# A change to a kernel

A Trainium2 kernel in raw Bass. Each change is traced through the code before it is run; then its result is given, and at the end why.

## The inputs

From the reference program:

~~~python
D_MODEL = 1024
BATCH = 1
SEQ = 512
DEPTH = 2
HEAD_DIM = 64
N_GROUP_HEADS = 4
GROUP_WIDTH = N_GROUP_HEADS * HEAD_DIM
N_MIXERS = 4
MIX_WIDTH = N_MIXERS * GROUP_WIDTH
ROPE_THETA = 500000.0
ROPE_FRACTION = 4
RMS_EPS = 1e-6
MOBA_BLOCK = 256
MOBA_TOPK = 3
MOBA_Q_CHUNK = 16
RWKV_DECAY_LORA = 64
RWKV_A_LORA = 64
RWKV_GATE_LORA = 128
RWKV_LN_EPS = 64e-5
RWKV_SPLITS = [GROUP_WIDTH, RWKV_DECAY_LORA, GROUP_WIDTH, GROUP_WIDTH, RWKV_A_LORA, RWKV_GATE_LORA]
RWKV_WIDTH = sum(RWKV_SPLITS)
SGU_CHUNK = 128
DIFF_QK_DIM = HEAD_DIM // 2
DIFF_Q_BLOCK = 128
DIFF_SUBLN_EPS = 1e-5
A_COLS = 3 * GROUP_WIDTH
B_COLS = RWKV_WIDTH
C_COLS = 2 * GROUP_WIDTH
D_COLS = 3 * GROUP_WIDTH
IN_WIDTH = A_COLS + B_COLS + C_COLS + D_COLS
N_EXPERT_GROUPS = 4
EXPERTS_PER_GROUP = 8
N_EXPERTS = N_EXPERT_GROUPS * EXPERTS_PER_GROUP
EXPERT_TOPK = 2
EXPERT_FF = D_MODEL // 2
MOE_ROW_BLOCK = 128
kernel_name = 'hybrid_moba_rwkv7_sgu_diffattn_hmoe'
~~~

The reference program's inputs, by name, type and shape:

~~~text
x: float32 [1, 512, 1024]
norm1_g: float32 [2, 1024]
w_in: float32 [2, 1024, 3072]
rwkv_mu: float32 [2, 1024]
rwkv_w0: float32 [2, 256]
rwkv_w2: float32 [2, 64, 256]
rwkv_a0: float32 [2, 256]
rwkv_a2: float32 [2, 64, 256]
rwkv_g2: float32 [2, 128, 256]
rwkv_kk: float32 [2, 256]
rwkv_ka: float32 [2, 256]
rwkv_rk: float32 [2, 4, 64]
rwkv_ln_g: float32 [2, 256]
rwkv_ln_b: float32 [2, 256]
sgu_ln_g: float32 [2, 256]
sgu_ln_b: float32 [2, 256]
sgu_w: float32 [2, 4, 128, 128]
sgu_b: float32 [2, 4, 128]
diff_lq1: float32 [2, 32]
diff_lk1: float32 [2, 32]
diff_lq2: float32 [2, 32]
diff_lk2: float32 [2, 32]
diff_subln_g: float32 [2, 64]
w_out: float32 [2, 1024, 1024]
norm2_g: float32 [2, 1024]
router_group_w: float32 [2, 1024, 4]
router_group_b: float32 [2, 4]
router_expert_w: float32 [2, 1024, 32]
router_expert_b: float32 [2, 32]
moe_w_gate: float32 [2, 32, 1024, 512]
moe_w_up: float32 [2, 32, 1024, 512]
moe_w_down: float32 [2, 32, 512, 1024]
final_g: float32 [1024]
~~~

## The kernel

This version passes the check below. Parts that the changes do not touch are left out, as marked.

~~~python
import math
from contextlib import ExitStack
import concourse.bass as bass
from concourse import mybir
import numpy as np
F32 = mybir.dt.float32
I32 = mybir.dt.int32
U8 = mybir.dt.uint8
ALU = mybir.AluOpType
ACT = mybir.ActivationFunctionType
AX = mybir.AxisListType
P = 128
SEQ, D, DEPTH = 512, 1024, 2
NT = SEQ // P
KD = D // P
HEADS, HD, GW = 4, 64, 256
NE, GROUPS, EPG, FF = 32, 4, 8, 512
KF = FF // P
CAP = 64
NOV = (2 * SEQ - NE) // CAP
ROWS = (NE + NOV) * CAP
# ... lines 22 to 43 left out
def build(nc, x, w_in, w_out, pcol, prow, w2a2, g2, sguT, router, norm2_g, w_gate, w_up, w_down,
          final_g, cf, cm, out):
    ctx, of_layer = ExitStack(), ExitStack()
    with ctx:
        def sb(name, n, dt=F32):
            return ctx.enter_context(nc.sbuf_tensor(name, [P, n], dt))
        def view(t, lo, n, pat=None, **kw):
            v = t[:, lo:lo + n]
            return v.rearrange(pat, **kw) if pat else v
        sems = []
        def sem(name):
            sems.append(of_layer.enter_context(nc.semaphore(name)))
            return sems[-1]
        X = sb("X", NT * D)
        XNTb = sb("XNT", KD * SEQ)
        RING = sb("RING", 6 * 4096)
        TOK = sb("TOK", 4 * 2048)
        XSb = sb("XS", 8 * SEQ)
        SC = sb("SCAN", 4096)
        CFs = sb("CF", NCF)
        CMs = sb("CM", 14 * P, U8)
        PCs = sb("PCOL", NPC)
        PRs = sb("PROW", NPR)
        OMU = sb("OMU", 8)
        OKA = sb("OKA", 2)
        RT = sb("ROUTER", KD * NR)
        SM = sb("SMALL", 300)
        IDX = sb("IDX", 8, I32)
        WT = sb("WT", 8)
        OVI = sb("OVI", NOV + 1, I32)
        IOTA = sb("IOTA", CAP)
        PSALL = ctx.enter_context(nc.psum_tensor("banks", [P, 8 * BN], F32))
        PS = [PSALL[:, i * BN:(i + 1) * BN] for i in range(8)]
        def cst(name):
            lo, n = CF[name]
            return CFs[:, lo:lo + n]
        def pc(name, i):
            return PCs[:, PC[name][0] + i:PC[name][0] + i + 1]
        def pr(name):
            lo, n = PR[name]
            return PRs[:, lo:lo + n]
        X3 = X[:, :].rearrange("p (i d) -> p i d", i=NT)
        XNT = XNTb[:, :].rearrange("p (k t) -> p k t", k=KD)
        QKT = view(XNTb, 0, 2048, "p (j t) -> p j t", j=4)
        PB = view(XNTb, 2048, 2048, "p (b m t) -> p b m t", b=2, m=2)
        MT = view(XNTb, 0, 3072, "p (j t) -> p j t", j=6)
        SLOT = [RING[:, s * 4096:(s + 1) * 4096] for s in range(6)]
        SC0 = 3 * 4096
        XN = view(RING, SC0, 4096, "p (i d) -> p i d", i=NT)
        WORK = [view(RING, SC0 + 516 * i, 516) for i in range(7)]
        UB = view(RING, SC0, 4096, "p (u n) -> p u n", u=8)
        DB = view(RING, SC0 + 4096, 1024, "p (u n) -> p u n", u=8)
        EB = view(RING, SC0 + 5120, 1024, "p (u n) -> p u n", u=8)
        MB = view(RING, SC0 + 6144, 1024, "p (u n) -> p u n", u=8)
        FIN = [view(RING, SC0 + 6144 + 512 * i, 512) for i in range(2)]
        TT = view(RING, SC0 + 7168, 1536, "p (w m n) -> p w m n", w=3, m=4)
        ZB = view(RING, SC0 + 8704, 128)
        SA = view(RING, SC0 + 8832, 128)
        ST = view(RING, SC0 + 8960, 128)
        PT = view(RING, SC0 + 9088, 1024, "p (b t) -> p b t", b=2)
        Y = view(RING, SC0 + 10112, 1024, "p (c t) -> p c t", c=2)
        W2A2 = view(RING, SC0 + 11136, 256)
        G2 = view(RING, SC0 + 11392, 256)
        SGT = view(RING, SC0 + 11648, 512, "p (h t) -> p h t", h=HEADS)
        TK = [view(TOK, b * 2048, 2048, "p (i n) -> p i n", i=NT) for b in range(4)]
        QKV = {"A": TK[0], "D": TK[2]}
        BLOCK_TO = [TK[0], TK[1], TK[3], TK[2]]
        VAD, UV = TK[1], TK[3]
        XS = XSb[:, :].rearrange("p (g t) -> p g t", g=8)
# ... lines 113 to 119 stand in the diff
        XT = view(TOK, 6144, KD * P, "p (k s) -> p k s", k=KD)
        HS = view(XSb, 0, 256)
        HID = view(XSb, 256, 256)
        HT = view(XSb, 512, 256, "p (j s) -> p j s", j=2)
        YS = [view(XSb, 1280 + b * 512, 512) for b in range(2)]
        YG = [view(TOK, n * 1024, 1024) for n in range(8)]
        RW = view(XSb, 3328, 768)
        HOT = view(XSb, 2304, NT * P, "p (i s) -> p i s", i=NT)
        PICKS = view(XSb, 1024, (NT + 2) * NE)
        small_at = [0]
        def small(n):
            lo = small_at[0]
            small_at[0] += n
            assert small_at[0] <= 300
            return SM[:, lo:lo + n]
        ss1, rs1, ss2, rs2 = small(4), small(4), small(4), small(4)
        epend, enbeg, carry = small(8), small(8), small(8)
        nmx, sums, rsum = small(48), small(48), small(48)
        lamt, lamv = small(4), small(1)
        bnv, bns, srs = small(8), small(24), small(4)
        dss = small(16)
        xslots = nc.dram_tensor("x_slots", (ROWS, D), F32).ap()
        yslots = nc.dram_tensor("y_slots", (ROWS, D), F32).ap()
        xs_e = xslots.rearrange("(e s) d -> e s d", s=CAP)
        ys_e = yslots.rearrange("(e s) d -> e s d", s=CAP)
        def y_rows(e):
            return ys_e[bass.ds(e, 1)].rearrange("a s (n d) -> (a n) s d", n=2)
        xs_2 = xslots[0:NE * CAP].rearrange("(c s) d -> c s d", s=2 * CAP)
        wg_v = w_gate.rearrange("l e (p k) f -> (l e) p (k f)", p=P)
        wu_v = w_up.rearrange("l e (p k) f -> (l e) p (k f)", p=P)
        wd_v = w_down.rearrange("l e (k p) d -> (l e) p k d", p=P)
        const_in = ctx.enter_context(nc.semaphore("const_in"))
        x_in = ctx.enter_context(nc.semaphore("x_in"))
        first_norm = ctx.enter_context(nc.semaphore("first_norm"))
        slots_zeroed = ctx.enter_context(nc.semaphore("slots_zeroed"))
        zero_tile = ctx.enter_context(nc.semaphore("zero_tile"))
        scattered = ctx.enter_context(nc.semaphore("scattered"))
        y2_stored = [ctx.enter_context(nc.semaphore(f"y2_stored{h}")) for h in range(2)]
        gathered = [ctx.enter_context(nc.semaphore(f"gathered{n}")) for n in range(8)]
        with nc.Block() as block:
            @block.sync
            def _(sp):
                sp.dma_start(X3, x.rearrange("b (i p) d -> p (b i) d", p=P)).then_inc(x_in, 16)
                sp.dma_start(CFs[:, :], cf).then_inc(const_in, 16)
                sp.dma_start(SLOT[5][:, 0:14 * P], cm).then_inc(const_in, 16)
                sp.wait_ge(const_in, 32)
            @block.vector
            def _(dve):
                dve.wait_ge(const_in, 32)
                nc.vector.tensor_copy(CMs[:, :], SLOT[5][:, 0:14 * P])
                ones = CFs[:, CF["ones"][0]:CF["ones"][0] + CAP]
                nc.vector.tensor_tensor_scan(IOTA[:, :], ones, ones, -1.0, ALU.mult, ALU.add)
                dve.wait_ge(first_norm, 4)
                nc.vector.tensor_scalar(rs1, ss1, 1.0 / D, RMS_EPS, ALU.mult, ALU.add).then_inc(first_norm, 1)
                dve.wait_ge(first_norm, 6)
                nc.vector.reciprocal(rs1, rs1).then_inc(first_norm, 1)
            @block.scalar
            def _(act):
                act.wait_ge(x_in, 16)
                for i in range(NT):
                    nc.scalar.activation(XNTb[:, i * D:(i + 1) * D], X3[:, i, :], ACT.Square,
                                         accum_out=ss1[:, i:i + 1]).then_inc(first_norm, 1)
                act.wait_ge(first_norm, 5)
                nc.scalar.activation(rs1, rs1, ACT.Sqrt).then_inc(first_norm, 1)
            @block.gpsimd
            def _(pool):
                nc.gpsimd.memset(XR, 0.0).then_inc(zero_tile, 1)
        params_in, pcol_in = sem("params_in"), sem("pcol_in")
        g2row_in = sem("g2row_in")
        slot_full = [sem(f"slot_full{s}") for s in range(6)]
        prep_done = sem("prep_done")
        n1_squares, n1_scaled = sem("n1_squares"), sem("n1_scaled")
        n1_turned = sem("n1_turned")
        n1_copied_a, n1_copied_v = sem("n1_copied_a"), sem("n1_copied_v")
        proj_ps, xs_scaled, xs_mixed, proj_copied = sem("proj_ps"), sem("xs_scaled"), sem("xs_mixed"), sem("proj_copied")
        lora_in = sem("lora_in")
        vec, gp, root_in, root_out = sem("vec"), sem("gp"), sem("root_in"), sem("root_out")
        cs_ready, exps_ready, scan_in, kk_sq = sem("cs_ready"), sem("exps_ready"), sem("scan_in"), sem("kk_sq")
        gelu_done, sgu_v, sgu_ps, sgu_w = sem("gelu_done"), sem("sgu_v"), sem("sgu_ps"), sem("sgu_w")
        roped = {m: sem(f"roped{m}") for m in "AD"}
        mix = {}
        for m in "AD":
            mix[m] = {n: sem(f"{n}{m}") for n in (
                "qk_ps", "qk_copied", "scores", "maxed", "exped", "probs", "pt_ps", "pt_copied", "o_ps", "o_done",
                "eye", "prod_ps", "prod_masked", "turn_ps", "turned", "m1_ps", "m1_copied",
                "de_ps", "de_merged", "z_ps", "z_copied", "sa_ps", "sa_copied", "y_ps", "y_copied", "s_ps", "s_done",
                "fin_in", "fin_ps", "fin_sq", "y_done") if (n, m) != ("probs", "A")}
        mixed_done, mt_ps, mt_a, mt_v = sem("mixed_done"), sem("mt_ps"), sem("mt_a"), sem("mt_v")
        res_ps, res_added = sem("res_ps"), sem("res_added")
        n2_squares, n2_scaled, n2_turned, n2_copied_a, n2_copied_v = (
            sem("n2_squares"), sem("n2_scaled"), sem("n2_turned"), sem("n2_copied_a"), sem("n2_copied_v"))
        logits, exp_in, exp_done, chosen, ranks, routed = sem("logits"), sem("exp_in"), sem("exp_done"), sem("chosen"), sem("ranks"), sem("routed")
        rt_scaled = sem("rt_scaled")
        xt_ps, xt_copied = sem("xt_ps"), sem("xt_copied")
        gate_ps, up_ps, gated, hidden = sem("gate_ps"), sem("up_ps"), sem("gated"), sem("hidden")
# ... lines 215 to 221 stand in the diff
        lam_in, sgu_done = sem("lam_in"), sem("sgu_done")
        PROJ = ([("b", g) for g in range(8)] + [("t", (0, 0))] + [("l", n) for n in range(6)]
                + [("n", c) for c in range(2)] + [("t", (0, i)) for i in range(1, NT)]
                + [("t", (b, i)) for b in range(1, 4) for i in range(NT)])
        LATE = PROJ.index(("t", (1, 1)))
        bank_of = [g % 8 if g < LATE else (0, 5)[g % 2] for g in range(len(PROJ))]
        def mixer_steps():
            steps = ([("P", q) for q in range(4)] + ["T"] + [("L", n) for n in range(1, 7)] + [(part, ch) for ch in range(4) for part in "ZBS"]
                     + ["F", "G"])
            rwkv = [(c, m, step) for c, m in ((0, "A"), (1, "D")) for step in steps]
            rwkv.remove((0, "A", "G"))
            units = [(m, u) for m in "AD" for u in range(18)]
            for g in range(LATE, len(PROJ)):
                yield "proj", (g,)
                for _ in range(4 if g == LATE else 1):
                    yield "rwkv", rwkv.pop(0)
                if PROJ[g] == ("t", (2, NT - 1)):
                    yield "sgu_in", ()
                if PROJ[g] == ("t", (3, 1)):
                    yield "sgu_out", ()
            for n, step in enumerate(rwkv):
                yield "rwkv", step
                for mu in [units.pop(0) for _ in range(UNITS_PER_STEP[n])]:
                    yield "attn", mu
        def run_mixers(**do):
            for kind, args in mixer_steps():
                if kind in do:
                    do[kind](*args)
# ... lines 250 to 255 stand in the diff
            with nc.Block() as block:
                @block.sync
                def _(sp):
                    one = bass.ds(layer, 1)
                    sp.dma_start(PCs[:, :], pcol[one].rearrange("a p n -> p (a n)")).then_inc(pcol_in, 16)
                    for n in range(6):
                        if n >= 3:
                            sp.wait_ge(proj_ps, BLOCK_USED[n - 3])
                        sp.dma_start(SLOT[n % 3], w_in[one, n].rearrange("a p n -> p (a n)")).then_inc(slot_full[n % 3], 16)
                        if n > 0:
                            continue
                        for dst, src in ((PRs[:, :], prow[one, :].to_broadcast([P, NPR])),
                                         (W2A2, w2a2[one].rearrange("a p n -> p (a n)")),
                                         (G2, g2[one].rearrange("a p n -> p (a n)")),
                                         (SGT, sguT[one].rearrange("a p h t -> p (a h) t")),
                                         (RT[:, :], router[one].rearrange("a p n -> p (a n)"))):
                            sp.dma_start(dst, src).then_inc(params_in, 16)
# ... lines 273 to 306 stand in the diff
                        with sp.Fori(0, nov) as j:
# ... lines 308 to 321 stand in the diff
                            sp.sem_inc(pe_passed, 1)
                    sp.sem_inc(ov_end, 1)
                @block.tensor
                def _(pe):
                    mm, tr = nc.tensor.matmul, nc.tensor.transpose
                    ident = cst("ident")
                    for i in range(NT):
                        pe.wait_ge(n1_scaled, i + 1)
                        for k in range(KD):
                            last = tr(PS[k][:, i * P:(i + 1) * P], XN[:, i, k * P:(k + 1) * P], ident)
                            if i == NT - 1:
                                last.then_inc(n1_turned, 1)
                    def project(g):
                        kind, a = PROJ[g]
                        bank = PS[bank_of[g]]
                        before = [q for q in range(g) if bank_of[q] == bank_of[g]]
                        if before:
                            if before[-1] < 8:
                                pe.wait_ge(xs_mixed, before[-1] + 1)
                            else:
                                pe.wait_ge(proj_copied, before[-1] - 7)
                        if kind == "b":
                            n, j = g // 4, g % 4
                            if j == 0:
                                pe.wait_ge(slot_full[n], 16)
                            w = SLOT[n].rearrange("p (k n) -> p k n", k=KD)
                            for k in range(KD):
                                if g == 0:
                                    pe.wait_ge((n1_copied_a, n1_copied_v)[k % 2], k // 2 + 1)
                                last = mm(bank[:, :], w[:, k, j * P:(j + 1) * P], XNT[:, k, :], start=(k == 0), stop=(k == KD - 1))
                            last.then_inc(proj_ps, 1)
                        elif kind == "t":
                            b, i = a
                            n = b + 2
                            if i == 0:
                                pe.wait_ge(slot_full[n % 3], 16 * (n // 3 + 1))
                            w = SLOT[n % 3].rearrange("p (k n) -> p k n", k=KD)
                            for k in range(KD):
                                last = mm(bank[:, :], XNT[:, k, i * P:(i + 1) * P], w[:, k, :], start=(k == 0), stop=(k == KD - 1))
                            last.then_inc(proj_ps, 1)
                        elif kind == "n":
                            pe.wait_ge(kk_sq, a + 1)
                            mm(bank[:, :], cst("head"), WORK[5 + a][:, 0:SEQ], start=True, stop=True).then_inc(proj_ps, 1)
                        else:
                            w, c = divmod(a, 2)
                            cols = slice(c * P, (c + 1) * P)
                            if a == 0:
                                pe.wait_ge(params_in, 80)
                                pe.wait_ge(lora_in, 1)
# ... lines 371 to 389 left out
                    def rwkv(c, m, step):
# ... lines 391 to 413 left out
                        elif step == "T":
                            pe.wait_ge(s["prod_masked"], 10)
                            for w, src in enumerate((BT[:, c, :], KT[:, c, :], XS[:, 3 + c, :])):
                                for ch in range(4):
                                    last = tr(PS[1 + w][:, ch * P:(ch + 1) * P], src[:, ch * P:(ch + 1) * P], ident)
# ... lines 419 to 487 left out
                    def attn(m, u):
                        s, nm = mix[m], 2 if m == "D" else 1
# ... lines 490 to 500 left out
                        if u < 16:
                            i, h = unit_of[u]
                            w = (i + 1) * P
                            for a in range(nm):
# ... lines 505 to 507 left out
                                if m == "A":
                                    rows = slice((h % 2) * 64, (h % 2) * 64 + 64)
                                else:
                                    rows = slice((h % 2) * 64 + a * 32, (h % 2) * 64 + a * 32 + 32)
                                bank = PS[5 + n % 2]
                                mm(bank[:, 0:w], QKT[rows, h // 2, i * P:w], QKT[rows, 2 + h // 2, 0:w], start=True, stop=False)
# ... lines 514 to 522 left out
                        if u >= 2:
# ... lines 524 to 528 left out
                            elif m == "D":
# ... lines 530 to 536 left out
                    def turn_outputs(j, bank, src, t):
                        for i in range(NT):
                            last = tr(PS[bank][:, i * P:(i + 1) * P], src[:, i, t * P:(t + 1) * P], ident)
                        last.then_inc(mt_ps, 1)
                    pe.wait_ge(mix["D"]["fin_in"], 4)
                    pe.wait_ge(mix["A"]["o_done"], 16)
                    for j, (src, t) in enumerate([(QKV["A"], 0), (QKV["A"], 1), (UV, 0), (UV, 1)]):
                        turn_outputs(j, 1 + j, src, t)
# ... lines 545 to 560 left out
                    for n, ks in ((0, (0, 1, 4, 5)), (0, (2, 3, 6, 7)), (1, range(KD))):
                        if n == 0 and ks[0] == 0:
                            pe.wait_ge(mt_a, 4)
                            pe.wait_ge(mix["D"]["o_done"], 16)
                        elif n == 0:
                            pe.wait_ge(mix["D"]["y_done"], 1)
                            pe.wait_ge(mixed_done, 1)
                            for t in range(2):
                                turn_outputs(4 + t, 5 + t, QKV["D"], t)
                            pe.wait_ge(mt_v, 2)
                        pe.wait_ge(slot_full[n], 48)
                        w = SLOT[n].rearrange("p (k n) -> p k n", k=KD)
                        for i in range(NT):
                            for k in ks:
                                src = Y[:, k - 2, :] if k in (2, 3) else MT[:, MT_OF[k], :]
                                last = mm(PS[4 * n + i][:, :], src[:, i * P:(i + 1) * P], w[:, k, :], start=(k == 0), stop=(k == KD - 1))
                            if ks[-1] == KD - 1:
                                last.then_inc(res_ps, 1)
                            if n == 1 and i >= 1:
                                turn_x(i - 1)
                            if n == 1 and i >= 2:
                                route_logits(i - 2)
                    turn_x(NT - 1)
                    route_logits(NT - 2)
                    route_logits(NT - 1)
                    pe.wait_ge(chosen, 1)
                    before_me = CFs[:, CF["unit"][0]:CF["unit"][0] + P]
                    for b in range(NT):
                        lo = b + 1 if b else 0
                        mm(PS[2][:, lo * NE:(NT + 1) * NE], cst("ones"), PICKS[:, (lo - b) * NE:(NT + 1 - b) * NE], start=(b == 0), stop=False)
                    mm(PS[2][:, 0:(NT + 1) * NE], before_me, PICKS[:, NE:], start=False, stop=True).then_inc(ranks, 1)
                    def pick_rows():
                        for half in range(2):
                            for i in range(NT):
                                last = mm(PS[6 + half][:, :], HOT[:, i, :], XN2[:, i, half * BN:(half + 1) * BN],
                                          start=(i == 0), stop=(i == NT - 1))
                            last.then_inc(picked, 1)
                    def turn_rows(n, done):
                        rows = XR[0:n, :].rearrange("s (p k) -> s p k", k=KD)
                        for k in range(KD):
                            last = tr(PS[k // 4][:, (k % 4) * P:(k % 4) * P + n], rows[:, :, k], ident[0:n, 0:n])
                        last.then_inc(done, 1)
                    def gate_or_up(w, bank, h):
                        w = w.rearrange("p (k n) -> p k n", k=KD)
                        for k in range(KD):
                            for f in range(2):
                                last = mm(bank[f * CAP:(f + 1) * CAP, 0:256], XT[:, k, h * CAP:(h + 1) * CAP], w[:, k, f * 256:(f + 1) * 256],
                                          start=(k == 0), stop=(k == KD - 1))
                        return last
                    def turn_hidden(done):
                        for j in range(2):
                            last = tr(PS[4][:, j * P:(j + 1) * P], HID[:, j * P:(j + 1) * P], ident)
                        last.then_inc(done, 1)
                    def down(w):
                        w = w.rearrange("p (k d) -> p k d", k=KF)
                        for k in range(KF):
                            f, j = divmod(k, 2)
                            for n in range(2):
# ... lines 619 to 635 stand in the diff
                            turn_rows(P, xt_ps)
                        pe.wait_ge(hidden, e + 1)
# ... lines 638 to 672 stand in the diff
                    ac = nc.scalar.activation
                    roots = [0]
                    def root(t):
                        roots[0] += 1
                        act.wait_ge(root_in, roots[0])
                        ac(t, t, ACT.Sqrt).then_inc(root_out, 1)
                    act.wait_ge(pcol_in, 16)
                    act.wait_ge(n1_scaled, 4)
                    for k in range(0, KD, 2):
                        act.wait_ge(n1_turned, k + 1)
                        ac(XNT[:, k, :], PS[k][:, :], ACT.Copy, scale=pc("g1", k)).then_inc(n1_copied_a, 1)
                    act.wait_ge(prep_done, 1)
                    for g in range(8):
                        act.wait_ge(proj_ps, g + 1)
                        ac(XS[:, g, :], PS[g][:, :], ACT.Copy, scale=OMU[:, g:g + 1]).then_inc(xs_scaled, 1)
                        if g == 0:
                            with act.If(layer < 1):
                                act.wait_ge(zero_tile, 1)
                                for rows, first in ((xs_e, 0), (ys_e, NE)):
                                    for e in range(first, NE + NOV, ZB_N):
                                        n = min(ZB_N, NE + NOV - e)
                                        act.dma_start(rows[e:e + n, :, :].rearrange("e s d -> s e d"),
                                                      XR[0:CAP, None, :].to_broadcast([CAP, n, D])).then_inc(slots_zeroed, 16)
                        if g == 6:
                            act.wait_ge(xs_mixed, 1)
                            ac(XS[0:64, 0, :], XS[0:64, 0, :], ACT.Tanh).then_inc(lora_in, 1)
                        if g == 7:
                            act.wait_ge(xs_mixed, 6)
                            ac(XS[:, 5, :], XS[:, 5, :], ACT.Sigmoid).then_inc(lora_in, 1)
                    def take(g):
                        kind, a = PROJ[g]
                        act.wait_ge(proj_ps, g + 1)
                        src = PS[bank_of[g]][:, :]
                        if kind == "t":
                            b, i = a
                            if b == 3 and i == 0:
                                act.wait_ge(slots_zeroed, 16 * ZEROING)
                            ac(BLOCK_TO[b][:, i, :], src, ACT.Copy).then_inc(proj_copied, 1)
                        elif kind == "n":
                            ac(WORK[5 + a][:, 0:SEQ], src, ACT.Sqrt).then_inc(proj_copied, 1)
                        else:
                            w, c = divmod(a, 2)
                            if w == 0:
                                ac(WORK[0 + c][:, 0:SEQ], src, ACT.Sigmoid, bias=pc("w0", c)).then_inc(proj_copied, 1)
                            elif w == 1:
                                ac(WORK[2 + c][:, 0:SEQ], src, ACT.Sigmoid, bias=pc("a0", c)).then_inc(proj_copied, 1)
                            else:
                                ac(XS[:, (0, 5)[c], :], src, ACT.Copy).then_inc(proj_copied, 1)
                    def decays(c):
# ... lines 722 to 766 left out
                    def attn(m, u):
                        s, nm = mix[m], 2 if m == "D" else 1
# ... lines 769 to 792 left out
                    for j in range(4):
                        act.wait_ge(mt_ps, j + 1)
# ... lines 795 to 799 left out
                    for i in range(NT):
                        act.wait_ge(res_added, 5 + i)
                        ac(TOK[:, i * D:(i + 1) * D], X3[:, i, :], ACT.Square, accum_out=ss2[:, i:i + 1]).then_inc(n2_squares, 1)
# ... lines 803 to 811 left out
                    ac(XR[:, 0:BN], PS[6][:, :], ACT.Copy).then_inc(pick_copied, 1)
                    with act.Fori(0, NE // 2) as i:
                        for h in range(2):
                            e = 2 * i + h
                            act.wait_ge(gate_ps, e + 1)
                            ac(HS, PS[2][:, 0:256], ACT.Silu).then_inc(gated, 1)
                    nov = act.value_load(OVI[0:1, NOV:NOV + 1], min_val=0, max_val=NOV)
                    with act.If(nov > 0):
                        with act.Fori(0, nov) as j:
                            act.wait_ge(gate_ps, NE + 1 + j)
                            ac(HS, PS[2][:, 0:256], ACT.Silu).then_inc(gated, 1)
                    for i in range(NT):
                        act.wait_ge(combined, 2 * i + 2)
                        ac(XNTb[:, i * D:(i + 1) * D], X3[:, i, :], ACT.Square, accum_out=ss1[:, i:i + 1]).then_inc(n1_squares, 1)
                    root(rs1)
                @block.vector
                def _(dve):
# ... lines 829 to 928 left out
                    def rwkv(c, m, step):
                        s = mix[m]
                        mask = lambda n, up: CMs[:, (7 * up + n) * P:(7 * up + n + 1) * P][:, None, :].to_broadcast([P, 4, P])
# ... lines 932 to 947 left out
                        elif step[0] == "L":
                            n = step[1]
                            for q in range(2):
                                for side in range(2):
# ... lines 952 to 955 left out
                                    dst = (DB, EB)[side][:, 4 * q:4 * q + 4, :]
                                    V.copy_predicated(dst, mask(n, side), PS[3 + side][:, :].rearrange("p (u n) -> p u n", u=4)).then_inc(s["de_merged"], 1)
# ... lines 958 to 988 left out
                    def attn(m, u):
                        s, nm = mix[m], 2 if m == "D" else 1
                        base = 0 if m == "A" else 16
                        if 1 <= u <= 16:
# ... lines 993 to 997 left out
                            if m == "D":
# ... lines 999 to 1020 left out
                    dve.wait_ge(mix["D"]["o_done"], 16)
                    o = QKV["D"][:, :, 0:GW].rearrange("p i (h n) -> p i h n", h=HEADS)
# ... lines 1023 to 1033 left out
                    dve.sem_inc(mixed_done, 1)
                    for j in range(4, 6):
                        dve.wait_ge(mt_ps, j + 1)
# ... lines 1037 to 1040 left out
                    def scale_x(i):
                        V.scalar_tensor_tensor(XN2[:, i, :], X3[:, i, :], rs2[:, i:i + 1], G2ROW, ALU.mult, ALU.mult).then_inc(n2_scaled, 1)
                    rw = RT[:, :].rearrange("p (k n) -> p k n", k=KD)
                    V.tensor_tensor(rw, rw, PCs[:, PC["g2"][0]:PC["g2"][0] + KD][:, :, None].to_broadcast([P, KD, NR]), ALU.mult).then_inc(rt_scaled, 1)
                    for g in range(8):
                        n, i = divmod(g, 4)
                        dve.wait_ge(res_ps, g + 1)
                        xv = X3[:, i, n * BN:(n + 1) * BN]
                        V.tensor_tensor(xv, PS[g][:, :], xv, ALU.add).then_inc(res_added, 1)
                        if n:
# ... lines 1051 to 1053 left out
                            rstd(rs2[:, i:i + 1], ss2[:, i:i + 1], 1.0 / D, RMS_EPS)
# ... lines 1055 to 1062 left out
                    L = rv(0, NT * NR).rearrange("p (i n) -> p i n", i=NT)
# ... lines 1064 to 1066 left out
                    def first_max(vals, n, down, top, hot):
# ... lines 1068 to 1071 left out
                        link(V.tensor_tensor(hot, hot, down[:, None, :].to_broadcast(wide), ALU.mult))
# ... lines 1073 to 1105 left out
                    pair = [P, NT, 2, CAP]
# ... lines 1107 to 1110 left out
                    link(V.tensor_scalar(ov, cnt, CAP + 0.5, None, ALU.is_ge))
                    for b in range(2, -(-SEQ // CAP)):
                        link(V.scalar_tensor_tensor(ov, cnt, b * CAP + 0.5, ov, ALU.is_ge, ALU.add))
# ... lines 1114 to 1117 left out
                    link(V.scalar_tensor_tensor(hop, hop, float(CAP), cst("hop"), ALU.mult, ALU.add))
# ... lines 1119 to 1121 left out
                    link(V.tensor_scalar(sl, rk, CAP - 0.5, None, ALU.is_ge))
# ... lines 1123 to 1143 left out
                    V.tensor_copy(XR[:, BN:D], PS[7][:, :]).then_inc(pick_copied, 1)
                    dve.wait_ge(xt_ps, 1)
                    copy_rows(P, xt_copied)
                    dve.sem_inc(y2_copied, 1)
                    def expert(i, h, first=False, last=False):
                        e = 2 * i + h
                        dve.wait_ge(gated, e + 1)
                        dve.wait_ge(up_ps, e + 1)
                        hide(hidden)
                        dve.wait_ge(ht_ps, e + 1)
                        copy_hidden(ht_copied)
                        if h == 1 and not last:
                            dve.wait_ge(xt_ps, i + 2)
                            copy_rows(P, xt_copied)
                        dve.wait_ge(y2_ps, e + 1)
                        if not first:
                            dve.wait_ge(y2_stored[h], 8 * NE * layer + 16 * i)
                        V.tensor_copy(YS[h], PS[5][:, :]).then_inc(y2_copied, 1)
                    for h in range(2):
                        expert(0, h, first=True)
                    with dve.Fori(1, NE // 2 - 1) as i:
                        for h in range(2):
                            expert(i, h)
                    expert(NE // 2 - 1, 0)
                    expert(NE // 2 - 1, 1, last=True)
                    nov = dve.value_load(OVI[0:1, NOV:NOV + 1], min_val=0, max_val=NOV)
                    with dve.If(nov > 0):
                        with dve.Fori(0, nov) as j:
                            dve.wait_ge(xt_ps, NE // 2 + 1 + j)
                            copy_rows(CAP, xt_copied)
                            dve.wait_ge(gated, NE + 1 + j)
                            dve.wait_ge(up_ps, NE + 1 + j)
# ... lines 1176 to 1178 left out
                            dve.wait_ge(y2_ps, NE + 1 + j)
                            dve.wait_ge(y2_stored[0], 8 * NE * (layer + 1))
                            dve.sem_inc(pe_passed, 1)
                            V.tensor_copy(YS[0], PS[5][:, :]).then_inc(ov_out, 1)
# ... lines 1183 to 1189 left out
                    rstd(rs1, ss1, 1.0 / D, RMS_EPS)
                @block.gpsimd
                def _(pool):
# ... lines 1193 to 1198 left out
                    def rope(m, scratch, heads, half):
# ... lines 1200 to 1203 left out
                        w = [view(RING, scratch + q * 256, 256, "p (i g n) -> p i g n", i=NT, g=heads) for q in range(4)]
# ... lines 1205 to 1217 left out
                    rope("D", SC0 + 11136, 16, 4)
                    pool.wait_ge(mix["A"]["y_ps"], 4)
                    for buf in (DB, EB):
                        G.tensor_copy(buf, eye).then_inc(mix["D"]["eye"], 1)
                    pool.wait_ge(n2_scaled, 4)
                    pool.wait_ge(slots_zeroed, 16 * ZEROING)
                    for n in range(8):
                        j, i = divmod(n, NT)
                        pool.wait_ge(routed, j + 1)
                        pool.indirect_dma_start(xslots[:, :], bass.IndirectOffsetOnAxis(ap=IDX[:, 4 * j + i:4 * j + i + 1], axis=0),
# ... lines 1228 to 1230 left out
                    with pool.Fori(0, NE // 2) as i:
# ... lines 1232 to 1238 left out
                    pool.wait_ge(ov_end, 1)
                    for n in range(8):
                        i, j = divmod(n, 2)
                        pool.indirect_dma_start(YG[n], None, yslots[:, :],
                                                bass.IndirectOffsetOnAxis(ap=IDX[:, 4 * j + i:4 * j + i + 1], axis=0)).then_inc(gathered[n], 16)
# ... lines 1244 to 1247 left out
        OUTB = view(TOK, 0, 4096, "p (i d) -> p i d", i=NT)
        with nc.Block() as block:
            @block.sync
            def _(sp):
                sp.dma_start(G2ROW, final_g.rearrange("(a n) -> a n", a=1).to_broadcast([P, D])).then_inc(fin_in, 16)
# ... lines 1253 to 1257 left out
            def _(dve):
                dve.wait_ge(fin_in, 16)
                for i in range(NT):
                    nc.vector.scalar_tensor_tensor(OUTB[:, i, :], X3[:, i, :], rs1[:, i:i + 1], G2ROW, ALU.mult, ALU.mult).then_inc(fin_done, 1)
def constants():
# ... lines 1263 to 1267 left out
    before, upto = t[:, None] < t[None, :], t[:, None] <= t[None, :]
# ... lines 1269 to 1273 left out
    for m, rot in (("A", HD // 4), ("D", HD // 8)):
# ... lines 1275 to 1280 left out
    put("slot0", np.arange(NE) * CAP)
    put("hop", (NE - 1 - np.arange(NE)) * CAP)
# ... lines 1283 to 1290 left out
def kernel(x, norm1_g, w_in, rwkv_mu, rwkv_w0, rwkv_w2, rwkv_a0, rwkv_a2, rwkv_g2, rwkv_kk, rwkv_ka, rwkv_rk,
# ... lines 1292 to 1296 left out
    L = DEPTH
# ... lines 1298 to 1306 left out
    def slots(w, cols):
        parts = [np.asarray(w)[:, :, c].reshape(L, KD, P, len(c)).transpose(0, 2, 1, 3).reshape(L, P, -1) for c in cols]
        return np.ascontiguousarray(np.stack(parts, 1))
# ... lines 1310 to 1332 left out
    out = nc.dram_tensor("out_dram", (1, SEQ, D), F32, kind="ExternalOutput").ap()
# ... lines 1334 to 1336 left out
~~~

## The check

Each version is built for the chip and then run in the instruction-level simulator with its race detector on. The run must end, and the outputs must be finite and agree with the reference within bounds. A version can fail by a data race, a semaphore race, a deadlock, NaN or inf, wrong values, a read of memory that it has not written, or a refusal by the build. The simulator fills memory that was never written with NaN and refuses most reads of bytes that still belong to an earlier tile.

## Change 1, to the kernel above

~~~diff
--- before.py
+++ after.py
@@ -113,7 +113,8 @@
         AR = view(SC, 0, 2048, "p (c m w t) -> p c m w t", c=2, m=4, w=2)
         BT = view(SC, 2048, 1024, "p (c t) -> p c t", c=2)
         KT = view(SC, 3072, 1024, "p (c t) -> p c t", c=2)
-        G2ROW = view(SC, 0, D)
+        G2ROW = view(TOK, 7168, D)
+        EXTRA = [SC[:, :], XNTb[:, :], TOK[:, 1024:5120]]
         XN2 = view(TOK, 0, 4096, "p (i d) -> p i d", i=NT)
         X2T = view(XSb, 0, 4096, "p (i k t) -> p i k t", i=NT, k=KD)
         XR = view(TOK, 4096, 1024)
@@ -215,7 +216,8 @@
         ht_ps, ht_copied = sem("ht_ps"), sem("ht_copied")
         pe_passed = sem("pe_passed")
         y2_ps, y2_copied = sem("y2_ps"), sem("y2_copied")
-        ov_gate, ov_up, ov_down, ov_rows, ov_out, ov_st, ov_end = (sem(f"ov_{n}") for n in ("gate", "up", "down", "rows", "out", "st", "end"))
+        ov_out, ov_st, ov_end = sem("ov_out"), sem("ov_st"), sem("ov_end")
+        extra_full = [sem(f"extra_full{m}") for m in range(3)]
         combined = sem("combined")
         first_hot, picked, pick_copied = sem("first_hot"), sem("picked"), sem("pick_copied")
         rows_full, rows_sent = sem("rows_full"), sem("rows_sent")
@@ -250,6 +252,10 @@
         def copied(*group):
             return PROJ.index(group) - 7
         BLOCK_USED = [4, 8] + [PROJ.index(("t", (b, NT - 1))) + 1 for b in range(4)]
+        full0 = (3, 3, 2, 0, 0, 0)
+        def ring(e, m):
+            h = (e + 1) % 2 if e >= 3 else e
+            return (2 + 3 * h + m) % 6
         MT_OF = {0: 0, 1: 1, 4: 2, 5: 3, 6: 4, 7: 5}
         unit_of = [(i, h) for i in range(NT) for h in range(HEADS)]
         with nc.Fori(0, DEPTH) as layer:
@@ -273,34 +279,43 @@
                     for n in range(2):
                         sp.wait_ge(proj_ps, BLOCK_USED[n + 3])
                         sp.dma_start(SLOT[n], w_out[one, n].rearrange("a p n -> p (a n)")).then_inc(slot_full[n], 16)
-                    def load(e, h, waits, parts=(0, 1, 2)):
+                    def load(e, first, waits, parts=(0, 1, 2)):
                         for m in parts:
                             v = (wg_v, wu_v, wd_v)[m]
-                            s = (2 + 3 * h + m) % 6
+                            s = ring(first, m)
+                            dst, full = (EXTRA[m], extra_full[m]) if first == 2 else (SLOT[s], slot_full[s])
                             sp.wait_ge(*waits[m])
                             src = v[bass.ds(layer * NE + e, 1)]
                             if m < 2:
-                                sp.dma_start(SLOT[s], src.rearrange("a p n -> p (a n)")).then_inc(slot_full[s], 16)
+                                sp.dma_start(dst, src.rearrange("a p n -> p (a n)")).then_inc(full, 16)
                             else:
-                                sp.dma_start(SLOT[s].rearrange("p (k d) -> p k d", k=KF),
-                                             src.rearrange("a p k d -> p (a k) d")).then_inc(slot_full[s], 16)
+                                sp.dma_start(dst.rearrange("p (k d) -> p k d", k=KF),
+                                             src.rearrange("a p k d -> p (a k) d")).then_inc(full, 16)
                     load(0, 0, [(proj_ps, BLOCK_USED[5]), (mixed_done, 1), (mixed_done, 1)])
+                    load(2, 2, [(mixed_done, 1)], (0,))
+                    sp.wait_ge(mt_ps, 6)
                     sp.dma_start(G2ROW, norm2_g[one, :].to_broadcast([P, D])).then_inc(g2row_in, 16)
                     load(1, 1, [(res_ps, 8), (res_ps, 8), (res_ps, 8)])
                     def load_rows(c):
                         sp.dma_start(XR, xs_2[bass.ds(c, 1)].rearrange("a s d -> s (a d)")).then_inc(rows_full, 16)
-                    free = [(gate_ps, 1), (up_ps, 1), (y2_ps, 1)]
-                    load(2, 0, free, (0, 1))
+                    load(2, 2, [None, (res_ps, 8)], (1,))
+                    read = lambda n: [(gate_ps, n), (up_ps, n), (y2_ps, n)]
+                    load(3, 3, read(1), (0, 1))
                     sp.wait_ge(rows_sent, 1)
+                    sp.wait_ge(xt_ps, 1)
                     load_rows(1)
-                    load(2, 0, free, (2,))
-                    load(3, 1, [(gate_ps, 2), (up_ps, 2), (y2_ps, 2)])
-                    with sp.Fori(2, NE // 2) as i:
+                    load(2, 2, [None, None, (n2_scaled, NT)], (2,))
+                    load(3, 3, read(1), (2,))
+                    sp.wait_ge(xt_ps, 2)
+                    load_rows(2)
+                    load(4, 4, read(2))
+                    load(5, 5, read(4))
+                    with sp.Fori(3, NE // 2) as i:
                         sp.wait_ge(xt_ps, i)
                         load_rows(i)
                         for h in range(2):
                             e = 2 * i + h
-                            load(e, h, [(gate_ps, e - 1), (up_ps, e - 1), (y2_ps, e - 1)])
+                            load(e, 4 + h, read(e - 1))
                     sp.wait_ge(routed, 3)
                     nov = sp.value_load(OVI[0:1, NOV:NOV + 1], min_val=0, max_val=NOV)
                     with sp.If(nov > 0):
@@ -308,14 +323,14 @@
                             e = sp.value_load(OVI[0:1, bass.ds(j, 1)], min_val=0, max_val=NE - 1)
                             w = layer * NE + e
                             sp.wait_ge(xt_ps, NE // 2)
-                            sp.dma_start(XR[0:CAP, :], xs_e[bass.ds(j + NE, 1)].rearrange("a s d -> s (a d)")).then_inc(ov_rows, 16)
+                            sp.dma_start(XR[0:CAP, :], xs_e[bass.ds(j + NE, 1)].rearrange("a s d -> s (a d)")).then_inc(rows_full, 16)
                             sp.wait_ge(gate_ps, NE - 1)
-                            sp.dma_start(SLOT[2], wg_v[bass.ds(w, 1)].rearrange("a p n -> p (a n)")).then_inc(ov_gate, 16)
+                            sp.dma_start(SLOT[ring(1, 0)], wg_v[bass.ds(w, 1)].rearrange("a p n -> p (a n)")).then_inc(slot_full[ring(1, 0)], 16)
                             sp.wait_ge(up_ps, NE - 1)
-                            sp.dma_start(SLOT[3], wu_v[bass.ds(w, 1)].rearrange("a p n -> p (a n)")).then_inc(ov_up, 16)
+                            sp.dma_start(SLOT[ring(1, 1)], wu_v[bass.ds(w, 1)].rearrange("a p n -> p (a n)")).then_inc(slot_full[ring(1, 1)], 16)
                             sp.wait_ge(y2_ps, NE - 1)
-                            sp.dma_start(SLOT[4].rearrange("p (k d) -> p k d", k=KF),
-                                         wd_v[bass.ds(w, 1)].rearrange("a p k d -> p (a k) d")).then_inc(ov_down, 16)
+                            sp.dma_start(SLOT[ring(1, 2)].rearrange("p (k d) -> p k d", k=KF),
+                                         wd_v[bass.ds(w, 1)].rearrange("a p k d -> p (a k) d")).then_inc(slot_full[ring(1, 2)], 16)
                             sp.wait_ge(ov_out, j + 1)
                             sp.dma_start(y_rows(j + NE), YS[0]).then_inc(ov_st, 16)
                             sp.wait_ge(ov_st, 16 * (j + 1))
@@ -619,17 +634,19 @@
                                 last = mm(PS[5][n * CAP:(n + 1) * CAP, :], HT[:, j, f * CAP:(f + 1) * CAP], w[:, k, n * BN:(n + 1) * BN],
                                           start=(k == 0), stop=(k == KF - 1))
                         return last
-                    full0 = (3, 3, 2, 0, 0, 0)
-                    def weights(m, i, h):
-                        slot = (2 + 3 * h + m) % 6
+                    def weights(m, first, i=0):
+                        slot = ring(first, m)
                         pe.wait_ge(slot_full[slot], 16 * (i + full0[slot] + 1))
                         return SLOT[slot]
-                    def expert(i, h, last=False):
+                    def extra(m):
+                        pe.wait_ge(extra_full[m], 16)
+                        return EXTRA[m]
+                    def expert(i, h, of, last=False):
                         e = 2 * i + h
                         if h == 0:
                             pe.wait_ge(xt_copied, i + 1)
-                        gate_or_up(weights(0, i, h), PS[2], h).then_inc(gate_ps, 1)
-                        gate_or_up(weights(1, i, h), PS[3], h).then_inc(up_ps, 1)
+                        gate_or_up(of(0), PS[2], h).then_inc(gate_ps, 1)
+                        gate_or_up(of(1), PS[3], h).then_inc(up_ps, 1)
                         if h == 1 and not last:
                             pe.wait_ge(rows_full, 16 * (i + 1))
                             pe.sem_inc(pe_passed, 1)
@@ -638,35 +655,35 @@
                         turn_hidden(ht_ps)
                         pe.wait_ge(y2_copied, e + 1)
                         pe.wait_ge(ht_copied, e + 1)
-                        down(weights(2, i, h)).then_inc(y2_ps, 1)
+                        down(of(2)).then_inc(y2_ps, 1)
                     pe.wait_ge(n2_scaled, NT)
                     pe.wait_ge(first_hot, 1)
                     pick_rows()
                     pe.wait_ge(pick_copied, 2)
                     turn_rows(P, xt_ps)
-                    with pe.Fori(0, NE // 2 - 1) as i:
-                        for h in range(2):
-                            expert(i, h)
-                    expert(NE // 2 - 1, 0)
-                    expert(NE // 2 - 1, 1, last=True)
+                    for h in range(2):
+                        expert(0, h, lambda m: weights(m, h))
+                    expert(1, 0, extra)
+                    with pe.Fori(1, NE // 2 - 1) as i:
+                        expert(i, 1, lambda m: weights(m, 3, i))
+                        expert(i + 1, 0, lambda m: weights(m, 4, i))
+                    expert(NE // 2 - 1, 1, lambda m: weights(m, 3, NE // 2 - 1), last=True)
                     nov = pe.value_load(OVI[0:1, NOV:NOV + 1], min_val=0, max_val=NOV)
                     with pe.If(nov > 0):
                         with pe.Fori(0, nov) as j:
-                            pe.wait_ge(ov_rows, 16 * (j + 1))
+                            pe.wait_ge(rows_full, 16 * (j + NE // 2))
                             pe.sem_inc(pe_passed, 1)
                             turn_rows(CAP, xt_ps)
                             pe.wait_ge(xt_copied, NE // 2 + 1 + j)
-                            pe.wait_ge(ov_gate, 16 * (j + 1))
-                            gate_or_up(SLOT[2], PS[2], 0).then_inc(gate_ps, 1)
-                            pe.wait_ge(ov_up, 16 * (j + 1))
-                            gate_or_up(SLOT[3], PS[3], 0).then_inc(up_ps, 1)
+                            again = lambda m: weights(m, 1, j + NE // 2 - 1)
+                            gate_or_up(again(0), PS[2], 0).then_inc(gate_ps, 1)
+                            gate_or_up(again(1), PS[3], 0).then_inc(up_ps, 1)
                             pe.wait_ge(hidden, NE + 1 + j)
                             pe.sem_inc(pe_passed, 1)
                             turn_hidden(ht_ps)
                             pe.wait_ge(y2_copied, NE + 1)
                             pe.wait_ge(ht_copied, NE + 1 + j)
-                            pe.wait_ge(ov_down, 16 * (j + 1))
-                            down(SLOT[4]).then_inc(y2_ps, 1)
+                            down(again(2)).then_inc(y2_ps, 1)
                     pe.nop()
                 @block.scalar
                 def _(act):
~~~

### Trace

1. The diff, hunk by hunk.
 - Views: `G2ROW` moves from SC 0..1024 to TOK 7168..8192. `EXTRA` is new: all of SC, all of XNTb, and TOK 1024..5120.
 - Semaphores: `ov_gate`, `ov_up`, `ov_down`, `ov_rows` go; `extra_full[0..2]` come, opened with `sem`.
 - `full0` moves out, and `ring(e, m)` gives the slot triple.
 - Sync queue: expert 2 loads into `EXTRA`; experts 3, 4, 5 get their own loads; the loop starts at 3. `load_rows(1)` gains `wait_ge(xt_ps, 1)`, and G2ROW gains `wait_ge(mt_ps, 6)`.
 - Overflow loads: slots 2,3,4 become `ring(1, m)`, counted on `slot_full` and `rows_full`.
 - Tensor queue: `weights(m, first, i)` and `extra(m)`; the loop body becomes experts 2i+1 and 2i+2; overflow waits are renumbered.

2. Slots. `ring(0,m)` = 2,3,4 and `ring(1,m)` = 5,0,1. `ring(3,m)` has h = 0, so 2,3,4; `ring(4,m)` has h = 1, so 5,0,1; `ring(5,m)` is 2,3,4 again. In the loop, even experts use `4 + 0`, slots 5,0,1, and odd experts use 2,3,4. The tensor side reads odd experts through `weights(m, 3, i)` and even ones through `weights(m, 4, i)`, so both sides agree.

3. Do the counts agree? Slot 2 is filled by n = 2, n = 5, expert 0, then expert 3: 64. The wait for expert 3 is 16*(1+2+1) = 64. Slot 5 is filled by expert 1, then expert 4: 32, against 16*(1+0+1) = 32. Slot 0 has n = 0, n = 3 and w_out (48), then expert 1 (64) and expert 4 (80), against 16*(1+3+1) = 80. Last trip: expert 31 with i = 15 waits 16*18 = 288 on slot 2; its loads are 2 + expert 0 + the 15 odd experts 3..31 = 18. These match.

4. Does a refill wait for the right reader? Expert 3 waits for counts of 1 (expert 0 done), expert 4 for 2 (expert 1), expert 5 for 4 (experts 0..3), expert 6 for 5 (experts 0..4). Each names the last user of its slots. Overflow takes 5,0,1, last used by expert 30, and waits for `NE - 1` = 31. Slot 5 then holds 1 + 14 = 15 fills, and the overflow wait for j = 0 is 16*(15+0+1) = 256, the 16th fill. Rows: 15 loads before overflow, and the wait is 16*(0+16) = 256, also the 16th. All correct.

5. Can the sync queue and the tensor queue block each other? `xt_ps` 1 comes from `turn_rows` after the pick, before any expert. `load_rows(1)` follows, and experts 0 and 1 need only slots already requested. `xt_ps` 2 comes in expert 1 after `rows_full` 16, which row load 1 gives. `load(4)` needs `y2_ps` 2 and `load(5)` needs `y2_ps` 4. Expert 3 is the fourth, and its own `turn_rows` needs `rows_full` 32, given by `load_rows(2)` issued earlier. The loop then waits for `xt_ps` 3, raised in expert 3. No cycle is visible.

6. G2ROW in TOK 7168..8192 lies in UV (TOK 6144..8192). The transposes of UV are j = 2,3, and `mt_ps` 6 covers them. XT ends at 7168, so there is no overlap. `YG[7]` shares these bytes, but it comes after `ov_end`, long after `n2_scaled`. Closed.

7. EXTRA[0] is SC, holding AR, BT and KT of the mixer. Its load waits for `mixed_done` 1, which followed the mixer before; old G2ROW relied on it for the first 1024 columns. The exact waits in front of that increment are left out, so the remaining columns rest on the same mixer end. EXTRA[1] is XNTb, last read as MT by the projection; `res_ps` 8 follows the last of those matmuls. The square outputs of the scalar queue in this phase go to TOK, and the XNTb squares come after `combined`. Nothing printed is against it.

8. EXTRA[2] is `TOK[:, 1024:5120]`, columns 1024 to 5119. Which live views lie there? XN2 is TOK 0..4096, and `XR = view(TOK, 4096, 1024)` is 4096..5120. XN2 was read by the pick and scatter; `rows_sent` 1 and `xt_ps` 1 precede on the sync queue. But XR lies wholly inside EXTRA[2]'s last 1024 columns.

9. Does XR still matter then? The sync queue issues `load_rows(1)`, a DMA writing XR with `.then_inc(rows_full, 16)`, and next `load(2, 2, [None, None, (n2_scaled, NT)], (2,))`, a DMA writing TOK 1024..5120. The only wait between is `n2_scaled` NT, which was met before the pick. The queue never waits for `rows_full`. The Trainium skill, DMA page, says two DMAs on the same engine or queue are not ordered in their writes and that the completion semaphore is needed. So columns 4096..5119 have two unordered writers on every schedule.

10. What follows on the same bytes? The tensor queue in expert 1 waits for `rows_full` 16 and runs `turn_rows`, reading XR, while the EXTRA[2] DMA has no wait tied to that read: a second unordered pair. Later `load_rows(2)` waits for `xt_ps` 2, not for `extra_full[2]`, and would overwrite the tail of expert 2's down weights before `down(of(2))` of expert 2 reads them. Wrong values would also result, but the unordered writes come earlier.

11. Ranking. Counts, slot reuse and queue progress hold by steps 2 to 5. The overlap of EXTRA[2] with XR is certain, independent of routing, and occurs in the first layer. With the race detector on, the forecast is that it is reported as a data race on TOK between the row load and the down-weight load, ahead of any comparison of values.

Verdict before the run: it fails with a data race (chance of passing: 3 in 100).

### Result

The version failed with a data race.

~~~text
RaceCondition: Single-core race (core 0)
WRITE(TOK) without proper synchronization with prior op WRITE(TOK) that updates rows_full to 16, but this WRITE only waited on rows_full >= 0. Both are SDMA packets (numbered per (queue, engine) ring, over the whole run, in the order their producers registered them): prior is packets on HWDGE queue of SP (qSPDynamicHW) engines 0,1,2,3,4,5,6,7,8,9,10,11,12,13,14,15 (#28 on engine 0); current is packets on HWDGE queue of SP (qSPDynamicHW) engines 0,1,2,3,4,5,6,7,8,9,10,11,12,13,14,15 (#29 on engine 0): same ring (engine 0), but no packet from #28 up to (not including) #29 carries DMB or WB, and  [cut]
Prior Instruction I-235 :  SP DMACopy wait:S[xt_ps]>=1 out=[dt.float32@TOK_set+4096:[[8192, 128], [1, 1024]]] in=[dt.float32@x_slots_set+131072:[[1024, 128], [1, 1024]]] queue=qSPDynamicHW mode=Copy oob_is_err=True cce_op=AluOpType.bypass single_packet=False ant_dge_precooked=True  update:S[rows_full]+=16
Current Instruction I-237 :  SP DMACopy wait:S[n2_scaled]>=4 out=[dt.float32@TOK_set+1024:[[8192, 128], [1024, 4], [1, 1024]], R64[SP_bcreg0_lo:SP_bcreg0_hi]] in=[dt.float32@in_w_down_set:R[SP_tmp_200][[1024, 128], [131072, 4], [1, 1024]], R64[SP_bcreg0_lo:SP_bcreg0_hi]] queue=qSPDynamicHW mode=Copy oob_is_err=True cce_op=AluOpType.bypass single_packet=False ant_dge_precooked=True  update:S[extra_full2]+=16
~~~

## Trying a fix

Steps 8 and 9 found it: `EXTRA[2]` at `TOK+1024` runs over `XR` at `TOK+4096`, so I-237 and I-235 write the same bytes, and I-237 waits only for `n2_scaled`. The message is cut after "WB, and". A repair can move `EXTRA[2]` onto `XN2`'s dead 0..4096, which also cures step 10.

~~~diff
--- before.py
+++ after.py
@@ -115,5 +115,5 @@
         KT = view(SC, 3072, 1024, "p (c t) -> p c t", c=2)
         G2ROW = view(TOK, 7168, D)
-        EXTRA = [SC[:, :], XNTb[:, :], TOK[:, 1024:5120]]
+        EXTRA = [SC[:, :], XNTb[:, :], TOK[:, 0:4096]]
         XN2 = view(TOK, 0, 4096, "p (i d) -> p i d", i=NT)
         X2T = view(XSb, 0, 4096, "p (i k t) -> p i k t", i=NT, k=KD)
~~~

The down weights of expert 2 now end where `XR` begins, and miss `XT` and `G2ROW`. The new columns 0..1023 are `XN2[:, 0, :]`, read by the pick and the scatter like the other three rows; `xt_ps` 1 and, likely, `rows_sent` 1 cover both before the load. The size stays 4096 and no count moves. The risk left is a hidden second fault, chiefly the load into all of `SC` behind `mixed_done`, whose waits are left out. Chance of passing: 86 in 100.

The patched version passed the check.

The pass confirms that `TOK[:, 0:4096]` clears both `XR` and the check; the patched version was not run on a chip. The patch cures the fault: the overlap in bytes is gone, no wait is added, and the change's prefetch stays. A `rows_full` wait before the load would not do, since `XR` is still in use. The cover by `rows_sent` and the one by `mixed_done` both rest on left-out lines, and only the pass speaks for them.

## Why change 1 failed

The deciding rule is on the DMA page of the Trainium skill: two DMAs from one queue are not ordered in their writes, and the completion semaphore of the first is what orders them. Before the change `XR` had no weight buffer over it. A chip would be harmed: even with both writes in order, the down weights of expert 2 and the rows of experts 2 and 3 would need the same bytes.

The trace in hindsight. The forecast before the run was right, and steps 8 and 9 decided it. The recounted values hold: 64, 32, 80 and 288 for the slot waits, 256 for the first overflow wait on slot 5 and for its rows. Step 7 rested on left-out lines before `mixed_done`, and step 8 on left-out lines for `rows_sent`. The patched version keeps `EXTRA[0]` and `EXTRA[1]` as they were, and its pass shows that the check finds no race there. The further pairs of step 10 were not reported by any run; the patched version lacks them, since `EXTRA[2]` no longer meets `XR`.

To carry over. When a change lays a prefetch buffer over old storage, compare its column range with every view of that tensor still being written or read. Where they meet, each earlier write and read of the shared bytes must be ordered before the load, and each later write after the last use of the loaded data. For an earlier DMA's write a wait on its completion semaphore gives that order; that both DMAs leave from one queue does not.
